# A change to a kernel

A Trainium2 kernel in raw Bass. Each change is traced through the code before it is run; then its result is given, and at the end why.

## The inputs

From the reference program:

~~~python
D_MODEL = 1024
BATCH = 1
SEQ = 256
DEPTH = 1
HEAD_DIM = 64
W_BR = D_MODEL // 2
N_BRANCH = 3
H_A = W_BR // HEAD_DIM
MOBA_BLOCK = 256
MOBA_TOPK = 3
MOBA_QCHUNK = 32
DIL_PAIRS = ((128, 1), (512, 4), (2048, 16))
N_DIL = len(DIL_PAIRS)
H_B = W_BR // HEAD_DIM
DIL_QCHUNK = 64
H_C = W_BR // HEAD_DIM
KV_C = 2
SWA_WINDOW = 128
N_BUCKETS = 32
REL_MAX_DIST = 2048
H_TOT = H_A + N_DIL * H_B + H_C
OFF_A = 0
OFF_B = H_A
OFF_C = H_A + N_DIL * H_B
EPS = 1e-6
NEG_INF = -1e30
SPLIT_SIZES = ([W_BR] * 4
               + [N_DIL * W_BR] * 3 + [W_BR]
               + [W_BR, KV_C * HEAD_DIM, KV_C * HEAD_DIM, W_BR]
               + [N_BRANCH * D_MODEL])
C_IN = int(sum(SPLIT_SIZES))
SPLIT_POINTS = [int(v) for v in np.cumsum(SPLIT_SIZES)[:-1]]
D_MIX = D_MODEL
ATTN_HEADS = (D_MIX // 2) // HEAD_DIM
ATTN_DIM = ATTN_HEADS * HEAD_DIM
CONV_DIM = D_MIX - ATTN_DIM
CONV_K = 3
IDX_HEADS = 8
IDX_DIM = 64
IDX_SCALE = (IDX_DIM ** -0.5) * (IDX_HEADS ** -0.5)
def setup_inputs(seed=0):
    out = dict(first_inputs(seed))
    for name, value in second_inputs(seed + 1).items():
        if name != "x":
            out[name + "_2"] = value
    return out
def setup_inputs(seed=0):
    import zlib
    import numpy as np
    out = dict(_drawn_inputs(seed))
    spreads = {}
    factors = {'ln_g': 3.984,
     'qk_g': 5.259,
     'sinks': 56.136,
     'norm1_g_2': 8.825,
     'q_norm_g_2': 64.0,
     'k_norm_g_2': 64.0,
     'kidx_norm_g_2': 48.888,
     'norm2_g_2': 8.0,
     'w_router_2': 3.931,
     'router_bias_2': 8.0,
     'w1_2': 3.971,
     'w3_2': 3.718,
     'w2_2': 3.7,
     'ws1_2': 3.541,
     'ws3_2': 3.36,
     'ws2_2': 3.353}
    for name, (base, spread) in spreads.items():
        noise = np.random.default_rng([zlib.crc32(name.encode()), seed]).standard_normal(out[name].shape)
        drawn = base * np.exp(spread * noise) if base else spread * noise
        out[name] = __import__('jax').numpy.asarray(drawn.astype(out[name].dtype))
    for name, factor in factors.items():
        out[name] = (out[name] * factor).astype(out[name].dtype)
    return out
~~~

## The kernel

This version passes the check below. Parts that the changes do not touch are left out, as marked.

~~~python
import math
import numpy as np
import concourse.bass as bass
from concourse import mybir
from contextlib import ExitStack
F32 = mybir.dt.float32
F32R = mybir.dt.float32r
I32 = mybir.dt.int32
ALU = mybir.AluOpType
ACT = mybir.ActivationFunctionType
AX = mybir.AxisListType
P = 128
TOK = 256
NT = TOK // P
DM = 1024
KT = DM // P
HD = 64
W_BR = 512
WK = W_BR // P
EPS = 1e-6
# ... lines 21 to 24 left out
FT = ED // P
TOP_KEYS = 64
TOPK_STEPS = 1 + 2 * TOP_KEYS // 8 + 2
SCALE = HD ** -0.5
# ... lines 29 to 31 left out
NREL_PAD = 384
CH = 512
N_ADA = 6 * DM // CH
C_ID, C_CAUS, C_FREQ, C_TRI, C_IOTA, C_THR_ROW = 0, 128, 384, 392, 520, 648
C_COL, C_EXP, C_THR, C_N = 776, 777, 778, 779
FAR = 1000.0
CHUNKS = (
    [("q", 0, 512, 0), ("k", 512, 512, 0), ("v", 1024, 512, 0), ("silu", 1536, 512, 0)]
    + [("q", 2048 + 512 * g, 512, 4 + 4 * g) for g in range(3)]
    + [("k", 3584 + 512 * g, 512, 4 + 4 * g) for g in range(3)]
    + [("v", 5120 + 512 * g, 512, 512 + 512 * g) for g in range(3)]
    + [("silu", 6656, 512, 1)]
# ... lines 44 to 46 left out
CHUNKS2 = [("qi", 3072, 512, 16), ("kiwi", 3584, 72, 24), ("q2", 1536, 512, 0), ("k2", 2048, 512, 8),
           ("v2", 2560, 512, 0), ("xc", 0, 512, 0), ("cg", 1024, 512, 0), ("bg", 512, 512, 0)]
N_QP, N_KP = 20, 18
V_COLS = 512 + 1536 + 128
def units_of(n):
    b, h = n // 8, n % 8
    if b == 0:
        return [(h // 2, h // 2, h % 2, 64 * h, h)]
    if b == 1:
# ... lines 56 to 80 stand in the diff
        if it[0] in SPLIT_OF and (SPLIT_OF[it[0]], it[1]) not in jobs:
            jobs.append((SPLIT_OF[it[0]], it[1]))
    s = []
    for it in steps:
        s.append(it)
        if it[0] == "start":
# ... lines 87 to 148 stand in the diff
    groups = [[("proj2", c, t)] for c in (0, 1, 2, 3, 5, 4, 6, 7) for t in range(NT)]
    take(2)
    s.append(("angles",))
# ... lines 152 to 158 left out
    take(1)
    s.extend(("topk", t) for t in range(NT))
    s.append(("rope", 1))
# ... lines 162 to 168 stand in the diff
            s += [("flip", n - 2), ("flip", n - 1)]
        take(1)
    s += [("flip", 30), ("flip", 31)] + [("value", n) for n in range(28, 32)] + [("mix_conv",), ("turn_branch", 3)]
# ... lines 172 to 175 left out
SCHEDULE = make_schedule()
RING = 2
JOBS, JOB = [], {}
LAST_STEP, FIRST_AT, LAST_AT = {}, {}, {}
# ... lines 180 to 186 stand in the diff
        if _key not in JOB:
            JOB[_key] = len(JOBS)
            FIRST_AT[len(JOBS)] = _at
            JOBS.append(_key)
        LAST_STEP[JOB[_key]] = _it
# ... lines 192 to 204 stand in the diff
UNIT = {ng: u for u, ng in enumerate(UNITS)}
N_BIAS = sum(n < 24 for n, _ in UNITS)
BIAS_SLOTS = 5
# ... lines 208 to 223 left out
NORMED = [it for it in BANKED if (it[0] == "proj" and CHUNKS[it[1]][0] in ("q", "k", "kv"))
          or (it[0] == "proj2" and CHUNKS2[it[1]][0] in ("q2", "k2", "kiwi"))]
NTH_NORM = {it: n for n, it in enumerate(NORMED)}
# ... lines 227 to 230 left out
BODY = 4
# ... lines 232 to 234 left out
NV = 2 * N_EXP
MAX_WORK = N_EXP + TOK * 8 // (P + 1)
def build(nc, a, out):
    ctx = ExitStack()
    with ctx:
        def sb(name, shape, dt=F32, stack=ctx):
            return stack.enter_context(nc.sbuf_tensor(name, shape, dt))
        sems = {}
        def S(name):
            if name not in sems:
                sems[name] = ctx.enter_context(nc.semaphore(name))
            return sems[name]
        ctx.enter_context(nc.allow_non_contiguous_dma(reason="small vectors onto partitions"))
        rel_dram = nc.dram_tensor("rel_rows", (40, NREL_PAD), F32, kind="Internal").ap()
# ... lines 249 to 257 left out
        g2 = sb("g2", [P, 3, HD])
        half_neg = sb("half_neg", [P, 8])
        c_col = sb("c_col", [P, 3, KT])
# ... lines 261 to 271 stand in the diff
        w_parts = [sb(f"w_{z}", [P, KT, CH], F32R, attention) for z in ("hi", "lo")]
        a_parts = [sb(f"a_{z}", [P, KT, TOK], F32R, attention) for z in ("hi", "lo")]
        ada_acc = sb("ada_acc", [P, 2, CH], F32, attention)
        sq = sb("squares", [P, CH], F32, attention)
        L = sb("logits", [P, 2, 3, 386], F32, attention)
        PT = sb("probsT", [P, 2, 3, 384], F32, attention)
        xn = PT[:, :, :, :].rearrange("p a g n -> p (a g n)")[:, 0:DM]
        spare = L[:, :, :, :].rearrange("p a g n -> p (a g n)")
        hot, relmask, relrow = spare[0:32, 0:384], spare[0:40, 384:768], spare[0:40, 768:1152]
# ... lines 281 to 284 left out
        bias = sb("bias", [P, BIAS_SLOTS, 256], F32, first)
        kT = sb("kT", [P, N_KP, TOK], F32, first)
        V = sb("V", [P, NT, V_COLS], F32, first)
        O = sb("O", [P, 2, NT, W_BR], F32, first)
        OT = sb("OT", [P, WK, TOK], F32, first)
        G = sb("merged", [P, NT, DM], F32, first)
# ... lines 291 to 331 left out
        order = sb("order", [NV, NV], F32, routing)
# ... lines 333 to 342 left out
        R = sb("rows2", [P, NT, 26, HD], F32, mixer)
# ... lines 344 to 348 left out
        score = sb("score", [P, 384], F32, mixer)
# ... lines 350 to 370 left out
        bank = [ctx.enter_context(nc.psum_tensor(f"bank{i}", [P, 512], F32)) for i in range(8)]
        proj_b, score_b, flip_b, value_b, turn_b = bank[0:2], bank[2:4], bank[4:6], bank[6], bank[7]
# ... lines 373 to 378 left out
        def view(j, kind):
            if kind == "down":
                return ring[:, (j + RING_OFFSET) % RING, 0:DOWN].rearrange("p (f n) -> p f n", f=FT)
            slot = ring[:, (j + RING_OFFSET) % RING, :]
            if kind == "k8":
                return slot.rearrange("p (k n) -> p k n", k=KT)
            if kind == "k4":
                return slot.rearrange("p (k n) -> p k n", k=WK)
            if kind == "kiwi":
                return slot[:, 0:KT * 72].rearrange("p (k n) -> p k n", k=KT)
            if kind == "kv":
                return slot[:, 0:KT * 256].rearrange("p (k n) -> p k n", k=KT)
            assert kind == "up"
            return slot.rearrange("p (m k n) -> p m k n", m=2, k=KT)
        def split_kind(name, arg):
            w = {"w_in": CHUNKS, "w_in_2": CHUNKS2}[name][arg][2] if name in ("w_in", "w_in_2") else CH
            return {CH: "k8", 256: "kv", 72: "kiwi"}[w], w
# ... lines 396 to 409 stand in the diff
            eng.wait_ge(S(f"ring_loaded_{j % RING}"), 16 * (2 if JOBS[j][0] == "shared_up" else 1)
                        + 16 * sum(1 for i in range(j % RING, j, RING)))
        @block.sync
        def _(sp):
            d_rows = "(p k) n -> p k n"
            def load(j):
                kind, arg = JOBS[j][0], JOBS[j][1:]
# ... lines 417 to 425 stand in the diff
                if kind == "w_in":
                    _, c0, w, _ = CHUNKS[arg[0]]
                    src = a["w_in"][0].rearrange(d_rows, k=KT)[:, :, c0:c0 + w]
                    sp.dma_start(view(j, "kv" if w == 256 else "k8"), src).then_inc(done, 16)
                elif kind == "w_in_2":
# ... lines 431 to 439 stand in the diff
                elif kind == "w_out":
                    src = a["w_out"][0].rearrange("(k p) n -> p k n", p=P)[:, :, CH * arg[0]:CH * arg[0] + CH]
                    sp.dma_start(view(j, "k8"), src).then_inc(done, 16)
                elif kind == "w_out_2":
                    src = a["w_out_2"][0].rearrange("(k p) n -> p k n", p=P)[:, :, CH * arg[0]:CH * arg[0] + CH]
                    sp.dma_start(view(j, "k8"), src).then_inc(done, 16)
                elif kind == "shared_up":
                    for m, name in enumerate(("ws1_2", "ws3_2")):
                        sp.dma_start(view(j, "up")[:, m], a[name][0].rearrange(d_rows, k=KT)).then_inc(done, 16)
# ... lines 449 to 479 stand in the diff
            sp.wait_ge(S("rows_turned"), 1)
# ... lines 481 to 520 left out
        def _(gp):
# ... lines 522 to 534 stand in the diff
            for it in RESULTS:
# ... lines 536 to 542 stand in the diff
                    gp.dma_start(relmask, a["c_mask"]).then_inc(small, 16)
                    gp.dma_start(tabT[:, :], a["rel_bias"].rearrange("h b -> b h")).then_inc(small, 16)
                    for i, name in ((1, "norm1_g_2"), (2, "norm2_g_2")):
                        gp.dma_start(ln_g[:, i, :], a[name][0].rearrange("(p k) -> p k", k=KT)).then_inc(small, 16)
                    gp.dma_start(c_col[:, 0, :], a["c_2"][0].rearrange("(p k) -> p k", k=KT)).then_inc(small, 16)
# ... lines 548 to 563 left out
                if it[0] == "split" and it[1:3] == POOL_SPLIT:
                    _, name, arg, p = it
                    kind, w = split_kind(name, arg)
                    gp.wait_ge(S("w_hi"), PIECES * SPLITS.index(POOL_SPLIT) + p + 1)
                    gp.tensor_tensor(w_parts[1][:, 2 * p:2 * p + 2, 0:w], view(JOB[POOL_SPLIT], kind)[:, 2 * p:2 * p + 2, :],
                                     w_parts[0][:, 2 * p:2 * p + 2, 0:w].bitcast(F32), ALU.subtract)\
# ... lines 570 to 576 stand in the diff
                        gp.tensor_scalar(pcol[:, :, NT + 2 * t + 1], consts[:, C_COL:C_COL + 1].to_broadcast([P, NV]),
                                         float(t * P), None, ALU.add).then_inc(S("token_columns"), 1)
# ... lines 579 to 616 left out
        def _(act):
            def x_square(x, t, nth):
# ... lines 619 to 625 stand in the diff
                        n = 2 * t + q
# ... lines 627 to 633 left out
            for it in RESULTS:
# ... lines 635 to 763 left out
                if it[0] == "index":
                    h = it[1]
                    act.wait_ge(S("index_product"), h + 1)
# ... lines 767 to 773 stand in the diff
                    i = HEADS.index(n)
                    act.wait_ge(S("maxed"), 2 * i + 2)
# ... lines 776 to 783 stand in the diff
                    i = HEADS.index(n)
# ... lines 785 to 792 stand in the diff
                    act.activation(rexp[:, :, :, :], rarg[:, :, :, :], ACT.Exp).then_inc(S("router_exp"), 1)
            for t in range(NT):
                for q in range(2):
                    act.wait_ge(S("h2_turned"), 2 * t + q + 1)
                    act.activation(h2[:, t, q * CH:(q + 1) * CH], bank[2 * t + q][:, :], ACT.Copy).then_inc(S("h2_copied"), 1)
# ... lines 798 to 841 left out
        def _(dve):
            n_scaled = 0
# ... lines 844 to 850 stand in the diff
            n_gt = 0
            for it in RESULTS:
# ... lines 853 to 932 left out
                if it == ("turn_branch", 3):
                    for t in range(NT):
                        dve.wait_ge(S("a_hi"), 14 + t + 1)
# ... lines 936 to 941 stand in the diff
                    ps = proj_b[n % 2]
                    free = S(f"bank_free_{n % 2}")
                    if it in NTH_NORM:
# ... lines 945 to 973 stand in the diff
                        dve.wait_ge(S("bank_full"), n + 1)
                        dve.tensor_copy(R[:, t, dst:dst + 8, :], ps[:, :].rearrange("p (h d) -> p h d", d=HD))\
# ... lines 976 to 1036 left out
                if kind0 == "out2":
# ... lines 1038 to 1041 left out
                    dve.wait_ge(S("bank_full"), n + 1)
                    dve.tensor_tensor(tmp, proj_b[n % 2][:, :], gate_bc[:, 0, hf * CH:hf * CH + CH], ALU.mult)\
                       .then_inc(S("mix_step"), 1)
                    dve.wait_ge(S("mix_step"), 2 * hf + t + 1)
# ... lines 1046 to 1056 stand in the diff
                            dve.wait_ge(S("c_step"), 3)
# ... lines 1058 to 1064 stand in the diff
                    c = it[1]
                    s, hf = c // 2, c % 2
                    k = TURN[it]
                    dve.wait_ge(S("turned"), k + 1)
# ... lines 1069 to 1078 left out
                if kind0 in ("score", "score_rest"):
                    n = it[1]
                    i = HEADS.index(n)
                    ng = len(units_of(n)) if n < 24 else 1
                    sink = 1 if 16 <= n < 24 else 0
# ... lines 1084 to 1092 stand in the diff
                            back = bias[:, u % BIAS_SLOTS, ::-1]
                            add = [back[:, P:2 * P], back]
                        else:
                            dve.wait_ge(S("selmask_ready"), 1)
                            add = [selmask[:, 0:P], selmask[:, P:3 * P]]
# ... lines 1098 to 1101 left out
                if kind0 == "score_rest":
                    if sink:
                        h = n - 16
                        for t in range(NT):
                            at = (P, 3 * P + 1)[t]
# ... lines 1107 to 1124 stand in the diff
                    dve.wait_ge(S("rden_ready"), i + 1)
                    for t in range(NT):
                        dve.wait_ge(S("value_product"), 2 * i + 2)
                        ps = value_of(n, t)
                        if n < 24:
                            o = O[:, n // 8 % 2, t, HD * (n % 8):HD * (n % 8) + HD]
# ... lines 1131 to 1141 stand in the diff
                    def chain(ins):
# ... lines 1143 to 1348 left out
        def _(pe):
# ... lines 1350 to 1356 left out
            def use_bank(n):
                if n >= 2:
                    bank_taken(pe, n - 2)
                return proj_b[n % 2]
            for it in SCHEDULE:
# ... lines 1362 to 1365 left out
                if kind0 in ("start", "norm"):
                    base = {("start",): 0, ("norm", 0): NT, ("norm", 1): 2 * NT}[it]
                    for t in range(NT):
                        pe.wait_ge(S("x_scaled"), base + t + 1)
                        for q in range(2):
# ... lines 1371 to 1375 left out
                            mm.then_inc(S("turned"), 1)
                if kind0 == "small":
# ... lines 1378 to 1390 stand in the diff
                            pe.wait_ge(S("turn_free"), TURN["turn_merged", 1, 1] + 1)
                        if kind0 == "proj2":
                            pe.wait_ge(S("a_lo"), 8)
                        if kind0 == "out2":
                            pe.wait_ge(S("a_lo"), 10)
                            pe.wait_ge(S("turn_free"), TURN["turn_branch", 3, 1] + 1)
# ... lines 1397 to 1403 stand in the diff
                                start, stop = (k == 0 and z == 0), (k == KT - 1 and z == 2)
# ... lines 1405 to 1407 left out
                                else:
                                    mm = pe.matmul(ps[:, 0:w], a_parts[za][:, k, t * P:(t + 1) * P],
# ... lines 1410 to 1416 stand in the diff
                    _, i, hf, t = it
                    j = JOB["w_branch", i]
# ... lines 1419 to 1692 left out
    sq = np.zeros((P, C_N), np.float32)
# ... lines 1694 to 1706 left out
    for row in range(40):
# ... lines 1708 to 1725 left out
    for name, value in given.items():
# ... lines 1727 to 1733 left out
~~~

## The check

Each version is built for the chip and then run in the instruction-level simulator with its race detector on. The run must end, and the outputs must be finite and agree with the reference within bounds. A version can fail by a data race, a semaphore race, a deadlock, NaN or inf, wrong values, a read of memory that it has not written, or a refusal by the build. The simulator fills memory that was never written with NaN and refuses most reads of bytes that still belong to an earlier tile.

## Change 1, to the kernel above

~~~diff
--- before.py
+++ after.py
@@ -56,25 +56,104 @@
         return [(4 + 4 * g + h // 2, 4 + 4 * g + h // 2, h % 2, 512 + 512 * g + 64 * h, 8 + 8 * g + h)
                 for g in range(3)]
     return [(16 + h // 2, 16 + h // 4, h % 2, 2048 + 64 * (h // 4), 32 + h)]
-FILL = [3] * 4 + [2] * 4 + [2, 1, 2] + [2, 2, 2, 1, 1] + [0, 2, 1, 1, 1, 1, 1, 0]
-SUMS = {n: 4 for n in range(1, 11)} | {16: 8}
 POOL_SPLIT = ("w_in_2", 4)
 SPLIT_OF = {"proj": "w_in", "out1": "w_out", "proj2": "w_in_2", "out2": "w_out_2"}
 PIECES = KT // 2
-def fill_groups():
-    groups, pending = [], None
+def first_order():
     chunks = [2, 3, 0, 1] + [c for c, ch in enumerate(CHUNKS) if c > 3 and ch[0] != "gate"]
+    steps = []
     for c in chunks:
         for t in range(NT):
-            groups.append([("proj", c, t)] + ([pending] if pending else []))
-            pending = ("turn", c, t) if CHUNKS[c][0] in ("q", "k", "kv") else None
+            steps += [("half", "proj", c, t), ("proj", c, t)]
     for i in range(3):
         for hf in range(2):
             for t in range(NT):
-                groups.append([("proj", len(chunks) + 2 * i + hf, t)])
-            for t in range(NT):
-                groups.append([("branch", i, hf, t)])
-    return groups
+                steps += [("half", "proj", len(chunks) + 2 * i + hf, t), ("proj", len(chunks) + 2 * i + hf, t)]
+            steps += [("branch", i, hf, t) for t in range(NT)]
+    return steps
+N_PIECES = N_ADA * KT // 2
+def first_block():
+    PE_US = {"half": 2.7, "proj": 2.7, "turn": 0.45, "score": 1.0, "score_rest": 1.0, "flip": 0.35, "value": 0.75,
+             "turn_branch": 1.6, "branch": 3.8, "ada_out": 1.0}
+    s, end, now = [], {}, 0.0
+    main = first_order()
+    turned = [it for it in main if it[0] == "proj" and CHUNKS[it[1]][0] in ("q", "k", "kv")]
+    last_turn = last_score = last_flip = last_value = -99.0
+    queue = {"scale": [("scale_rows",) + it for it in turned], "turn": [("turn",) + it[1:] for it in turned],
+             "exp": [("exp", n) for n in range(24)], "value": [], "flip": [("flip", n) for n in range(24)],
+             "score": [], "ada": [("ada", q // 4, q % 4) for q in range(N_PIECES)],
+             "ada_out": [("ada_out", c) for c in range(N_ADA)]}
+    for n in range(24):
+        queue["score"] += [("score", n), ("score_rest", n)]
+        queue["value"].append(("value", n))
+        if n % 8 == 7:
+            queue["value"].append(("turn_branch", n // 8))
+    def after(it, lag):
+        return end[it] + lag if it in end else math.inf
+    def ready(it):
+        kind = it[0]
+        if kind == "scale_rows":
+            return after(it[1:], SCALE_LAG)
+        if kind == "turn":
+            return max(after(("scale_rows", "proj") + it[1:], TURN_LAG), last_turn + BANK_LAG)
+        if kind == "score":
+            n = it[1]
+            need = {0: 1, 8: 9, 16: 15}.get(n)
+            at = last_score + UNIT_EVERY[n // 8]
+            return max(at, after(("turn", need, 1), 2.5)) if need else at
+        if kind == "score_rest":
+            return after(("score", it[1]), 0.0 if len(units_of(it[1])) == 1 else 3.0)
+        if kind == "exp":
+            return after(("score_rest", it[1]), 3.0 if len(units_of(it[1])) == 1 else 4.0)
+        if kind == "flip":
+            return after(("exp", it[1]), 4.0 if len(units_of(it[1])) == 1 else 5.0)
+        if kind == "value":
+            n = it[1]
+            need = {0: ("proj", 3, 1), 8: ("proj", 12, 1), 16: ("proj", 15, 1)}.get(n)
+            at = max(after(("flip", n), 3.0 if len(units_of(n)) == 1 else 4.0), last_value + 3.0)
+            return max(at, after(need, 4.0)) if need else at
+        if kind == "turn_branch":
+            at = max(after(("value", 8 * it[1] + 7), 5.0), last_turn + BANK_LAG)
+            return max(at, after(("branch", it[1] - 1, 1, 1), 0.5)) if it[1] else at
+        if kind == "ada":
+            return ADA_FROM + ADA_EVERY * (4 * it[1] + it[2])
+        if kind == "ada_out":
+            return max(after(("ada", it[1], 3), 7.0), last_turn + BANK_LAG)
+        if kind == "branch":
+            return after(("turn_branch", it[1]), 2.0)
+        return 0.0
+    order = ("scale", "turn", "exp", "value", "flip", "score", "ada", "ada_out")
+    while main or any(queue.values()):
+        if len(main) == len(first_order()) - 8 and ("small",) not in s:
+            s.append(("small",))
+        it = next((queue[k][0] for k in order if queue[k] and ready(queue[k][0]) <= now), None)
+        if it:
+            for k in order:
+                if queue[k] and queue[k][0] == it:
+                    queue[k].pop(0)
+        elif main and ready(main[0]) <= now:
+            it = main.pop(0)
+        else:
+            now = min([ready(queue[k][0]) for k in order if queue[k]] + [ready(it) for it in main[:1]])
+            continue
+        s.append(it)
+        us = PE_US.get(it[0], 0.0)
+        if it[0] in ("flip", "value"):
+            us *= len(units_of(it[1]))
+        if it[0] in ("score", "score_rest"):
+            us = {"score": min(2, len(units_of(it[1]))), "score_rest": max(0, len(units_of(it[1])) - 2)}[it[0]]
+        now += us
+        end[it] = now
+        if it[0] in ("turn", "turn_branch", "ada_out"):
+            last_turn = now
+        if it[0] == "score":
+            last_score = now
+        if it[0] == "value":
+            last_value = now
+    return s
+SCALE_LAG, TURN_LAG, BANK_LAG = 4.5, 2.5, 3.0
+UNIT_EVERY = (9.0, 15.0, 6.0)
+ADA_FROM, ADA_EVERY = 30.0, 6.5
 def with_splits(steps):
     jobs = []
     for it in steps:
@@ -87,62 +166,30 @@
             s += [("split",) + jobs[0] + (p,) for p in range(PIECES)]
         if it in (("norm", 0), ("value", 31)):
             s += held
-        if it[0] not in SPLIT_OF and it[0] != "branch":
+        main = it[1:] if it[0] == "half" else it
+        if main[0] not in SPLIT_OF and it[0] != "branch":
             continue
         nxt = None
-        last_gate = it[0] == "proj" and CHUNKS[it[1]][0] == "gate" and CHUNKS[it[1]][3] % (2 * CH) == CH
-        if (it[0] in SPLIT_OF and it[-1] == NT - 1 and not last_gate) or (it[0] == "branch" and it[2:] == (1, 1)):
-            job = ("w_in", len(CHUNKS) - 5 + 2 * it[1]) if it[0] == "branch" else (SPLIT_OF[it[0]], it[1])
-            at = jobs.index(job)
+        if main[0] in SPLIT_OF and main[-1] == NT - 1:
+            at = jobs.index((SPLIT_OF[main[0]], main[1]))
             nxt = jobs[at + 1] if at + 1 < len(jobs) else None
-        ahead = {("out1", 1, 1): PIECES // 2, ("proj2", 7, 1): 0}.get(it, PIECES)
         if nxt:
-            s += [("split",) + nxt + (p,) for p in range(ahead)]
-        s.append(("drain",) + it)
-        if nxt and ahead < PIECES:
-            held = [("split",) + nxt + (p,) for p in range(ahead, PIECES)]
+            lo, hi = (0, PIECES // 2) if it[0] == "half" else (PIECES // 2 if ("half",) + main in steps else 0, PIECES)
+            ahead = {("out1", 1, 1): PIECES // 2, ("proj2", 7, 1): 0}.get(it, hi)
+            s += [("split",) + nxt + (p,) for p in range(lo, ahead)]
+            if ahead < hi:
+                held = [("split",) + nxt + (p,) for p in range(ahead, hi)]
+        if it[0] != "half":
+            s.append(("drain",) + it)
+        if it[0] == "proj2" and CHUNKS2[it[1]][0] in ("q2", "k2", "kiwi"):
+            s.append(("scale_rows",) + it)
     return s
 def make_schedule():
-    s = [("start",)]
-    groups = fill_groups()
+    s = [("start",)] + first_block()
     def take(k):
         for _ in range(k):
             if groups:
                 s.extend(groups.pop(0))
-    take(4)
-    s.append(("small",))
-    ada = [("ada", c, part) for c in range(N_ADA) for part in range(KT // 2)]
-    def modulation(k):
-        for _ in range(k):
-            if ada:
-                _, c, part = ada.pop(0)
-                s.append(("ada", c, part))
-                if part == 2 and c:
-                    s.append(("ada_out", c - 1))
-    take(5)
-    def head(n, k, m=0):
-        s.append(("score", n))
-        take(1 if k > 0 else 0)
-        modulation(m - m // 2)
-        s.append(("score_rest", n))
-        if n % 24 >= 2:
-            s.append(("value", n - 2))
-        take(1 if k > 1 else 0)
-        modulation(m // 2)
-        if n % 24:
-            s.append(("flip", n - 1))
-        if n in (9, 17):
-            s.append(("turn_branch", n // 8 - 1))
-        take(k - 2)
-    for n in range(24):
-        head(n, FILL[n], SUMS.get(n, 0))
-        if n == 17:
-            s.append(("ada_out", N_ADA - 1))
-    assert not ada
-    s += [("flip", 23), ("value", 22)]
-    take(2)
-    s += [("value", 23), ("turn_branch", 2)]
-    take(99)
     s.append(("turn_merged",))
     s.extend(("out1", hf, t) for hf in range(2) for t in range(NT))
     s.append(("norm", 0))
@@ -162,7 +209,7 @@
     take(4)
     s.append(("turn2", 1))
     for n in range(24, 32, 2):
-        s += [("score", n), ("score", n + 1), ("score_rest", n), ("score_rest", n + 1)]
+        s += [("score", n), ("score", n + 1), ("score_rest", n), ("exp", n), ("score_rest", n + 1), ("exp", n + 1)]
         if n > 26:
             s += [("value", n - 4), ("value", n - 3)]
         if n > 24:
@@ -180,7 +227,7 @@
 def weights_used(it):
     if it[0] == "split":
         return it[1], it[2]
-    return {"ada": ("w_ada", it[1]), "branch": ("w_branch", it[1])}[it[0]] if it[0] in ("ada", "branch") else None
+    return ("w_branch", it[1]) if it[0] == "branch" else None
 for _at, _it in enumerate(SCHEDULE):
     _key = weights_used(_it)
     if _key:
@@ -192,13 +239,14 @@
         LAST_AT[JOB[_key]] = _at
 for _j in FIRST_AT:
     assert _j < RING or FIRST_AT[_j] > LAST_AT[_j - RING], (JOBS[_j], JOBS[_j - RING])
-SPLITS = [k for k in JOBS if k[0] not in ("w_ada", "w_branch")]
+SPLITS = [k for k in JOBS if k[0] != "w_branch"]
 for _key in (("shared_up",), ("shared_down",)):
     JOB[_key] = len(JOBS)
     JOBS.append(_key)
 RING_OFFSET = -JOB["shared_up",] % RING
 BANKED = [it for it in SCHEDULE if it[0] in SPLIT_OF or it[0] == "branch"]
-RESULTS = [it[1:] if it[0] == "drain" else it for it in SCHEDULE if it[0] not in SPLIT_OF and it[0] != "branch"]
+RESULTS = [it[1:] if it[0] == "drain" else it for it in SCHEDULE if it[0] not in SPLIT_OF and it[0] not in ("branch", "half")]
+HALVED = {it[1:] for it in SCHEDULE if it[0] == "half"}
 USE = {it: n for n, it in enumerate(BANKED)}
 HEADS = [it[1] for it in SCHEDULE if it[0] == "score"]
 UNITS = [(n, g) for n in HEADS for g in range(len(units_of(n)) if n < 24 else 1)]
@@ -261,11 +309,11 @@
         b_ada = sb("b_ada_cols", [P, 6, KT])
         gate_bc = sb("gate_bc", [P, 2, DM])
         mod = sb("mod_cols", [P, 4, KT])
-        msum = sb("mean_squares", [P, 8])
-        rstd = sb("rstd", [P, 8])
-        nmax = sb("neg_max", [P, 4, 2])
-        den = sb("den", [P, 4, 2])
-        rden = sb("rden", [P, 4, 2])
+        msum = sb("mean_squares", [P, 3, 8])
+        rstd = sb("rstd", [P, 3, 8])
+        nmax = sb("neg_max", [P, 8, 2])
+        den = sb("den", [P, 8, 2])
+        rden = sb("rden", [P, 8, 2])
         qn = sb("qn", [P, 2, CH])
         attention = ExitStack()
         ring = sb("ring", [P, RING, 4096], F32, attention)
@@ -396,14 +444,18 @@
         def raw_up(buf, kh, m):
             return buf[:, UP // 2 * m:UP // 2 * (m + 1)].rearrange("p (k n) -> p k n", k=KT)[:, 4 * kh:4 * kh + 4, :]
         def logits_of(n):
-            h = n - 24
-            return L[:, n % 2] if n < 24 else L[:, h % 2, h // 2 % 2:h // 2 % 2 + 1]
+            return L[:, n % 2] if 8 <= n < 16 else L[:, n % 2, n // 2 % 3:n // 2 % 3 + 1]
         def value_of(n, t):
             at = 128 * (n % 2) + 64 * t
             return (value_b if n < 24 else rows_b[1 - n % 2])[:, at:at + 64]
         def probsT_of(n):
-            h = n - 24
-            return PT[:, n % 2] if n < 24 else PT[:, h % 2, h // 2 % 2:h // 2 % 2 + 1]
+            return PT[:, n % 2] if 8 <= n < 16 else PT[:, n % 2, n // 2 % 3:n // 2 % 3 + 1]
+        def prior_of(n):
+            shared = [m for m in HEADS[:HEADS.index(n)] if m % 2 == n % 2
+                      and (8 <= m < 16 or 8 <= n < 16 or m // 2 % 3 == n // 2 % 3)]
+            return shared[-1] if shared else None
+        def n_units(n):
+            return len(units_of(n)) if n < 24 else 1
         def bank_taken(eng, n):
             eng.wait_ge(S(f"bank_free_{n % 2}"), n // 2 + 1)
         def job_ready(eng, j):
@@ -417,9 +469,7 @@
                 done = S(f"ring_loaded_{j % RING}")
                 if j >= RING:
                     last = LAST_STEP.get(j - RING, ("none",))
-                    if last[0] == "ada":
-                        sp.wait_ge(S("ada_summed"), last[1] + 1)
-                    elif last[0] == "branch":
+                    if last[0] == "branch":
                         sp.wait_ge(S("bank_full"), USE[last] + 1)
                     elif last[0] == "split":
                         sp.wait_ge(S("w_lo"), PIECES * (SPLITS.index(last[1:3]) + 1))
@@ -431,9 +481,6 @@
                     _, c0, w, _ = CHUNKS2[arg[0]]
                     src = a["w_in_2"][0].rearrange(d_rows, k=KT)[:, :, c0:c0 + w]
                     sp.dma_start(view(j, "kiwi" if w == 72 else "k8"), src).then_inc(done, 16)
-                elif kind == "w_ada":
-                    src = a["w_ada_2"][0].rearrange(d_rows, k=KT)[:, :, CH * arg[0]:CH * arg[0] + CH]
-                    sp.dma_start(view(j, "k8"), src).then_inc(done, 16)
                 elif kind == "w_branch":
                     src = a["w_branch"][0, arg[0]].rearrange("(k p) n -> p k n", p=P)
                     sp.dma_start(view(j, "k4"), src).then_inc(done, 16)
@@ -449,31 +496,53 @@
                 else:
                     sp.dma_start(view(j, "down"), a["ws2_2"][0].rearrange("(p f) n -> p f n", f=FT))\
                       .then_inc(done, 16)
-            at = 0
+            def load_bias(u):
+                n, g = UNITS[u]
+                row = units_of(n)[g][4]
+                if u >= BIAS_SLOTS:
+                    sp.wait_ge(S("logits"), u - BIAS_SLOTS + 1)
+                src = bass.AP(rel_dram.tensor, row * NREL_PAD, [[1, P], [1, 2 * P]])
+                sp.dma_start(bias[:, u % BIAS_SLOTS, :], src).then_inc(S(f"bias_loaded_{u % BIAS_SLOTS}"), 16)
+            def load_ada(q):
+                if q >= 2:
+                    c, part = (q - 2) // 4, (q - 2) % 4
+                    if part < 3:
+                        sp.wait_ge(S("ada_step"), (KT - 1) * c + 2 * part + 2)
+                    else:
+                        sp.wait_ge(S("ada_summed"), c + 1)
+                else:
+                    sp.wait_ge(S("x_scaled"), NT)
+                c, part = q // 4, q % 4
+                src = a["w_ada_2"][0].rearrange(d_rows, k=KT)[:, 2 * part:2 * part + 2, CH * c:CH * c + CH]
+                sp.dma_start(G[:, q % 2, :].rearrange("p (k n) -> p k n", k=2), src).then_inc(S(f"ada_loaded_{q % 2}"), 16)
             for it in SCHEDULE:
                 if it[0] == "start":
                     for t in range(NT):
                         sp.dma_start(G[:, t, :], a["x"][0, t * P:(t + 1) * P, :]).then_inc(S(f"x_loaded_{t}"), 16)
+                    for j in range(RING):
+                        load(j)
+                if it[0] == "small":
+                    sp.wait_ge(S("rel_ready"), 1)
+                    sp.dma_start(rel_dram, relrow).then_inc(S("rel_stored"), 16)
+                    sp.wait_ge(S("rel_stored"), 16)
+                    for u in range(BIAS_SLOTS - 1):
+                        load_bias(u)
+                    load_ada(0)
                 if it == ("out1", 0, 0):
                     sp.wait_ge(S("scored"), N_BIAS)
                     for t in range(NT):
                         sp.dma_start(x[:, t, :], a["x"][0, t * P:(t + 1) * P, :]).then_inc(S(f"x_loaded_{t}"), 16)
-                if it[0] == "score" and it[1] < 24:
-                    for g, (_, _, _, _, row) in enumerate(units_of(it[1])):
-                        u = UNIT[it[1], g]
-                        if u == 0:
-                            sp.wait_ge(S("rel_ready"), 1)
-                            sp.dma_start(rel_dram, relrow).then_inc(S("rel_stored"), 16)
-                            sp.wait_ge(S("rel_stored"), 16)
-                        if u >= BIAS_SLOTS:
-                            sp.wait_ge(S("logits"), u - BIAS_SLOTS + 1)
-                        src = bass.AP(rel_dram.tensor, row * NREL_PAD, [[1, P], [1, 2 * P]])
-                        sp.dma_start(bias[:, u % BIAS_SLOTS, :], src).then_inc(S(f"bias_loaded_{u % BIAS_SLOTS}"), 16)
-                if weights_used(it) == JOBS[at]:
-                    load(at)
-                    at += 1
-            for j in range(at, len(JOBS)):
-                load(j)
+                if it[0] in ("score", "score_rest") and it[1] < 24:
+                    ng = n_units(it[1])
+                    for g in range(0 if it[0] == "score" else 2, min(2, ng) if it[0] == "score" else ng):
+                        u = UNIT[it[1], g] + BIAS_SLOTS - 1
+                        if u < N_BIAS:
+                            load_bias(u)
+                if it[0] == "ada" and 4 * it[1] + it[2] + 1 < N_PIECES:
+                    load_ada(4 * it[1] + it[2] + 1)
+                for j in LAST_STEP:
+                    if LAST_STEP[j] == it and j + RING < len(JOBS):
+                        load(j + RING)
             for t in range(NT):
                 sp.wait_ge(S("h2_copied"), 2 * t + 2)
                 sp.dma_start(h2_rows[t * P:(t + 1) * P, :], h2[:, t, :]).then_inc(S("h2_stored"), 16)
@@ -522,13 +591,13 @@
             gp.memset(half_neg[:, :], -0.5).then_inc(S("half_neg_set"), 1)
             gp.memset(ones[:, :], 1.0).then_inc(S("ones_set"), 1)
             gp.wait_ge(S("half_neg_set"), 1)
-            def inverse_root(width, count, ready, nth, done):
+            def inverse_root(z, width, count, ready, nth, done):
                 gp.wait_ge(S(ready), nth)
-                gp.tensor_scalar(msum[:, 0:width], msum[:, 0:width], 1.0 / count, EPS, ALU.mult, ALU.add)\
+                gp.tensor_scalar(msum[:, z, 0:width], msum[:, z, 0:width], 1.0 / count, EPS, ALU.mult, ALU.add)\
                   .then_inc(S("mean_eps"), 1)
                 inverse_root.n += 1
                 gp.wait_ge(S("mean_eps"), inverse_root.n)
-                gp.tensor_tensor(rstd[:, 0:width], msum[:, 0:width], half_neg[:, 0:width], ALU.pow)\
+                gp.tensor_tensor(rstd[:, z, 0:width], msum[:, z, 0:width], half_neg[:, 0:width], ALU.pow)\
                   .then_inc(S(done), 1)
             inverse_root.n = 0
             nx = 0
@@ -536,7 +605,7 @@
                 if it[0] in ("start", "norm"):
                     for t in range(NT):
                         nx += 1
-                        inverse_root(1, DM, "x_squared", nx, "x_rstd")
+                        inverse_root(2, 1, DM, "x_squared", nx, "x_rstd")
                 if it[0] == "start":
                     small = S("small_loaded")
                     gp.dma_start(hot, a["c_hot"]).then_inc(small, 16)
@@ -570,7 +639,10 @@
                       .then_inc(S("w_lo"), 1)
                 if it in NTH_NORM:
                     kind = CHUNKS[it[1]][0] if it[0] == "proj" else CHUNKS2[it[1]][0]
-                    inverse_root({"kv": 2, "kiwi": 1}.get(kind, 8), HD, "head_sums", NTH_NORM[it] + 1, "head_rstd")
+                    m = NTH_NORM[it]
+                    if m >= 2:
+                        gp.wait_ge(S("normed"), m - 1)
+                    inverse_root(m % 2, {"kv": 2, "kiwi": 1}.get(kind, 8), HD, "head_sums", m + 1, "head_rstd")
                 if it[0] == "router":
                     gp.wait_ge(S("consts_loaded"), 16)
                     for t in range(NT):
@@ -619,7 +691,7 @@
                 if nth >= 1:
                     act.wait_ge(S("x_rstd"), nth)
                     act.wait_ge(S("x_scaled"), nth)
-                act.activation(spare[:, 0:DM], x[:, t, :], ACT.Square, accum_out=msum[:, 0:1]).then_inc(S("x_squared"), 1)
+                act.activation(spare[:, 0:DM], x[:, t, :], ACT.Square, accum_out=msum[:, 2, 0:1]).then_inc(S("x_squared"), 1)
             def round_turned_x(it):
                 for t in range(NT):
                     for q in range(2):
@@ -767,7 +839,7 @@
                     if h >= 2:
                         act.wait_ge(S("index_added"), h - 1)
                     act.activation(relu[:, h % 2, :], score_b[h % 2][:, 0:384], ACT.Relu).then_inc(S("relu_done"), 1)
-                if it[0] == "score_rest":
+                if it[0] == "exp":
                     n = it[1]
                     ng = len(units_of(n)) if n < 24 else 1
                     sink = 1 if 16 <= n < 24 else 0
@@ -776,8 +848,8 @@
                     for t in range(NT):
                         lo, w = (0, P + sink) if t == 0 else (P + 1, 2 * P + sink)
                         v = logits_of(n)[:, 0:ng, lo:lo + w]
-                        act.activation(v, v, ACT.Exp, bias=nmax[:, i % 4, t:t + 1],
-                                       accum_out=den[:, i % 4, t:t + 1]).then_inc(S("probs"), 1)
+                        act.activation(v, v, ACT.Exp, bias=nmax[:, i % 8, t:t + 1],
+                                       accum_out=den[:, i % 8, t:t + 1]).then_inc(S("probs"), 1)
                 if it[0] == "flip":
                     n = it[1]
                     ng = len(units_of(n)) if n < 24 else 1
@@ -785,8 +857,8 @@
                     for g in range(ng):
                         u = UNIT[n, g]
                         act.wait_ge(S("flipped"), u + 1)
-                        if i >= 2:
-                            act.wait_ge(S("value_product"), 2 * (i - 1) if n < 24 else max(48, 2 * (i - 3)))
+                        if prior_of(n) is not None:
+                            act.wait_ge(S("value_product"), 2 * HEADS.index(prior_of(n)) + 2)
                         act.activation(probsT_of(n)[:, g, :], flip_b[u % 2][:, 0:384], ACT.Copy).then_inc(S("probsT"), 1)
                 if it[0] == "router":
                     act.wait_ge(S("router_args"), 2)
@@ -844,7 +916,7 @@
             def x_scale(x, t):
                 nonlocal n_scaled
                 dve.wait_ge(S("x_rstd"), n_scaled + 1)
-                dve.tensor_scalar(xn, x[:, t, :], rstd[:, 0:1], None, ALU.mult).then_inc(S("x_scaled"), 1)
+                dve.tensor_scalar(xn, x[:, t, :], rstd[:, 2, 0:1], None, ALU.mult).then_inc(S("x_scaled"), 1)
                 n_scaled += 1
             def bc(ap2, n):
                 return ap2.unsqueeze(2).to_broadcast([ap2.shape[0], ap2.shape[1], n])
@@ -936,6 +1008,29 @@
                         sl = (slice(None), slice(WK, 2 * WK), slice(t * P, (t + 1) * P))
                         dve.tensor_tensor(a_parts[1][sl], turn_b[:, :].rearrange("p (b n) -> p b n", b=4),
                                           a_parts[0][sl].bitcast(F32), ALU.subtract).then_inc(S("turn_free"), 1)
+                if kind0 == "scale_rows":
+                    m, t = NTH_NORM[it[1:]], it[3]
+                    kind, _, _, dst = (CHUNKS if it[1] == "proj" else CHUNKS2)[it[2]]
+                    nh = {"kv": 2, "kiwi": 1}.get(kind, 8)
+                    dve.wait_ge(S("head_rstd"), m + 1)
+                    r8 = bc(rstd[:, m % 2, 0:nh], HD)
+                    dve.wait_ge(S("rows_copied"), m + 1)
+                    if kind in ("q", "k"):
+                        o = qn[:, m % 2, :].rearrange("p (h d) -> p h d", d=HD)
+                        dve.tensor_tensor(o, o, r8, ALU.mult).then_inc(S("normed"), 1)
+                    elif kind == "kv":
+                        o = qn[:, m % 2, 0:256].rearrange("p (g c d) -> p g c d", g=2, c=2)
+                        heads = qn[:, m % 2, 256:384].rearrange("p (h d) -> p h d", d=HD)
+                        dve.tensor_tensor(o[:, :, 0, :], heads, r8, ALU.mult).then_inc(S("kv_step"), 1)
+                        dve.tensor_tensor(o[:, :, 1, :], heads, r8, ALU.mult).then_inc(S("normed"), 1)
+                    else:
+                        gi = {"q2": 0, "k2": 1, "kiwi": 2}[kind]
+                        o = R[:, t, dst:dst + nh, :]
+                        dve.tensor_tensor(o, o, r8, ALU.mult).then_inc(S("r2_step"), 1)
+                        n_gt += 1
+                        dve.wait_ge(S("r2_step"), n_gt)
+                        gains = g2[:, gi:gi + 1, :].to_broadcast([P, nh, HD])
+                        dve.tensor_tensor(o, o, gains, ALU.mult).then_inc(S("normed"), 1)
                 if kind0 in ("proj", "proj2"):
                     n, t = USE[it], it[2]
                     kind, _, w, dst = (CHUNKS if kind0 == "proj" else CHUNKS2)[it[1]]
@@ -945,29 +1040,10 @@
                         m = NTH_NORM[it]
                         nh = {"kv": 2, "kiwi": 1}.get(kind, 8)
                         dve.wait_ge(S("squared"), m + 1)
-                        if m >= 1:
-                            dve.wait_ge(S("head_rstd"), m)
-                        dve.tensor_reduce(msum[:, 0:nh], sq[:, 0:nh * HD].rearrange("p (h d) -> p h d", d=HD),
+                        if m >= 2:
+                            dve.wait_ge(S("head_rstd"), m - 1)
+                        dve.tensor_reduce(msum[:, m % 2, 0:nh], sq[:, 0:nh * HD].rearrange("p (h d) -> p h d", d=HD),
                                           AX.X, ALU.add).then_inc(S("head_sums"), 1)
-                        dve.wait_ge(S("head_rstd"), m + 1)
-                        r8 = bc(rstd[:, 0:nh], HD)
-                        dve.wait_ge(S("rows_copied"), m + 1)
-                        if kind in ("q", "k"):
-                            o = qn[:, m % 2, :].rearrange("p (h d) -> p h d", d=HD)
-                            dve.tensor_tensor(o, o, r8, ALU.mult).then_inc(S("normed"), 1)
-                        elif kind == "kv":
-                            o = qn[:, m % 2, 0:256].rearrange("p (g c d) -> p g c d", g=2, c=2)
-                            heads = qn[:, m % 2, 256:384].rearrange("p (h d) -> p h d", d=HD)
-                            dve.tensor_tensor(o[:, :, 0, :], heads, r8, ALU.mult).then_inc(S("kv_step"), 1)
-                            dve.tensor_tensor(o[:, :, 1, :], heads, r8, ALU.mult).then_inc(S("normed"), 1)
-                        else:
-                            gi = {"q2": 0, "k2": 1, "kiwi": 2}[kind]
-                            o = R[:, t, dst:dst + nh, :]
-                            dve.tensor_tensor(o, o, r8, ALU.mult).then_inc(S("r2_step"), 1)
-                            n_gt += 1
-                            dve.wait_ge(S("r2_step"), n_gt)
-                            gains = g2[:, gi:gi + 1, :].to_broadcast([P, nh, HD])
-                            dve.tensor_tensor(o, o, gains, ALU.mult).then_inc(S("normed"), 1)
                     elif kind in ("v", "v2", "xc"):
                         pass
                     elif kind == "qi":
@@ -1046,11 +1122,11 @@
                     dve.tensor_tensor(o, o, tmp, ALU.add).then_inc(S(f"bank_free_{n % 2}"), 1)
                 if kind0 == "ada":
                     _, c, part = it
-                    j = JOB["w_ada", c]
+                    q = 4 * c + part
                     o = ada_acc[:, c % 2, :]
-                    w = view(j, "k8")
+                    w = G[:, q % 2, :].rearrange("p (k n) -> p k n", k=2)
+                    dve.wait_ge(S(f"ada_loaded_{q % 2}"), 16 * (q // 2 + 1))
                     if part == 0:
-                        job_ready(dve, j)
                         if c >= 2:
                             dve.wait_ge(S("turned"), TURN["ada_out", c - 2] + 1)
                         if c == 0:
@@ -1058,7 +1134,7 @@
                         dve.tensor_scalar(o, w[:, 0], c_col[:, 1, 0:1], None, ALU.mult).then_inc(S("ada_step"), 1)
                     for k in range(max(1, 2 * part), 2 * part + 2):
                         dve.wait_ge(S("ada_step"), (KT - 1) * c + k)
-                        dve.scalar_tensor_tensor(out=o, in0=w[:, k], scalar=c_col[:, 1, k:k + 1], in1=o,
+                        dve.scalar_tensor_tensor(out=o, in0=w[:, k - 2 * part], scalar=c_col[:, 1, k:k + 1], in1=o,
                                                  op0=ALU.mult, op1=ALU.add)\
                            .then_inc(S("ada_step" if k < KT - 1 else "ada_summed"), 1)
                 if kind0 == "ada_out":
@@ -1084,9 +1160,9 @@
                     buf = logits_of(n)
                     for g in range(0 if kind0 == "score" else 2, min(2, ng) if kind0 == "score" else ng):
                         u = UNIT[n, g]
-                        if i >= 2 and g == 0:
-                            prior = HEADS[i - 2] if n < 24 else max(23, n - 4)
-                            dve.wait_ge(S("flipped"), UNIT[prior, 0] + (len(units_of(prior)) if prior < 24 else 1))
+                        prior = prior_of(n)
+                        if prior is not None and g == 0:
+                            dve.wait_ge(S("flipped"), UNIT[prior, 0] + n_units(prior))
                         dve.wait_ge(S("scored"), u + 1)
                         if n < 24:
                             dve.wait_ge(S(f"bias_loaded_{u % BIAS_SLOTS}"), 16 * (u // BIAS_SLOTS + 1))
@@ -1107,18 +1183,18 @@
                             dve.tensor_copy(buf[:, 0, at:at + 1], sinks[:, h:h + 1]).then_inc(S("sink_set"), 1)
                         dve.wait_ge(S("sink_set"), 2 * h + 2)
                     dve.wait_ge(S("logits"), UNIT[n, ng - 1] + 1)
-                    if i >= 2:
-                        dve.wait_ge(S("probs"), 2 * i - 2)
+                    if i >= 8:
+                        dve.wait_ge(S("probs"), 2 * i - 14)
                     for t in range(NT):
                         lo, w = (0, P + sink) if t == 0 else (P + 1, 2 * P + sink)
-                        dve.tensor_reduce(nmax[:, i % 4, t:t + 1], buf[:, 0:ng, lo:lo + w],
+                        dve.tensor_reduce(nmax[:, i % 8, t:t + 1], buf[:, 0:ng, lo:lo + w],
                                           AX.XY, ALU.max, negate=True).then_inc(S("maxed"), 1)
                 if kind0 == "flip":
                     i = HEADS.index(it[1])
                     dve.wait_ge(S("probs"), 2 * i + 2)
-                    if i >= 4:
-                        dve.wait_ge(S("valued"), 2 * i - 6)
-                    dve.reciprocal(rden[:, i % 4, :], den[:, i % 4, :]).then_inc(S("rden_ready"), 1)
+                    if i >= 8:
+                        dve.wait_ge(S("valued"), 2 * i - 14)
+                    dve.reciprocal(rden[:, i % 8, :], den[:, i % 8, :]).then_inc(S("rden_ready"), 1)
                 if kind0 == "value":
                     n = it[1]
                     i = HEADS.index(n)
@@ -1131,11 +1207,11 @@
                             if n % 8 == 0 and t == 0:
                                 c = [k for k, ch in enumerate(CHUNKS) if ch[0] == "silu"][n // 8]
                                 bank_taken(dve, USE["proj", c, 1])
-                            dve.scalar_tensor_tensor(out=o, in0=ps, scalar=rden[:, i % 4, t:t + 1], in1=o,
+                            dve.scalar_tensor_tensor(out=o, in0=ps, scalar=rden[:, i % 8, t:t + 1], in1=o,
                                                      op0=ALU.mult, op1=ALU.mult).then_inc(S("valued"), 1)
                         else:
                             o = O2[:, t, HD * (n - 24):HD * (n - 24) + HD]
-                            dve.tensor_scalar(o, ps, rden[:, i % 4, t:t + 1], None, ALU.mult).then_inc(S("valued"), 1)
+                            dve.tensor_scalar(o, ps, rden[:, i % 8, t:t + 1], None, ALU.mult).then_inc(S("valued"), 1)
                 if kind0 in ("angles", "rope"):
                     step = S(kind0 + "_step")
                     k = 6 * NT if it == ("rope", 1) else 0
@@ -1378,13 +1454,17 @@
                     pe.wait_ge(S("small_loaded"), 16 * N_SMALL)
                     pe.matmul(bank[6][0:40, 0:NREL_PAD], tabT[:, :], hot, start=True, stop=True)\
                       .then_inc(S("rel_product"), 1)
-                if kind0 in SPLIT_OF:
+                if kind0 in SPLIT_OF or kind0 == "half":
+                    first_half, it = kind0 == "half", it[1:] if kind0 == "half" else it
+                    kind0 = it[0]
                     name, arg, t = SPLIT_OF[kind0], it[1], it[2]
                     n = USE[it]
                     m = SPLITS.index((name, arg))
                     kind, w = split_kind(name, arg)
-                    ps = use_bank(n)
-                    if n == 0 or (t == 0 and arg == 0):
+                    begins = first_half or it not in HALVED
+                    ks = range(KT) if it not in HALVED else range(KT // 2) if first_half else range(KT // 2, KT)
+                    ps = use_bank(n) if begins else proj_b[n % 2]
+                    if begins and (n == 0 or (t == 0 and arg == 0)):
                         if kind0 == "proj":
                             pe.wait_ge(S("a_lo"), 4)
                         if kind0 == "out1":
@@ -1397,7 +1477,7 @@
                     conv = kind0 == "proj2" and CHUNKS2[arg][0] in ("xc", "cg", "bg")
                     for q in range(2 if conv else 1):
                         ct = 2 * t + q
-                        for k in range(KT):
+                        for k in ks:
                             if t == 0 and q == 0 and k % 2 == 0:
                                 pe.wait_ge(S("w_lo"), PIECES * m + k // 2 + 1)
                             for z, (za, zw) in enumerate(PASSES):
@@ -1410,7 +1490,10 @@
                                                    w_parts[zw][:, k, 0:w], start=start, stop=stop)
                             if t == 1 and q == int(conv) and k % 2 and k < KT - 1:
                                 mm.then_inc(S("w_used"), 1)
-                    mm.then_inc(S("bank_full"), 1)
+                    if not first_half:
+                        mm.then_inc(S("bank_full"), 1)
+                    if first_half:
+                        continue
                 if kind0 == "branch":
                     n = USE[it]
                     ps = use_bank(n)
~~~

### Trace

1. The diff, in order:
   - `first_order` and `first_block` replace `fill_groups`, `FILL`, `SUMS` and `head`. They fix the order of half/proj, scale_rows, turn, score, exp, flip, value, ada, ada_out and branch.
   - `with_splits` emits splits after a "half" and emits `("scale_rows",)` for proj2.
   - The second attention gets "exp" steps. `w_ada` leaves `JOBS`, the filter of `SPLITS` and the ring.
   - `msum` and `rstd` grow to `[P, 3, 8]`; `nmax`, `den` and `rden` to `[P, 8, 2]`.
   - `logits_of` and `probsT_of` use three lanes per parity; `prior_of` guards reuse.
   - SP gets `load_bias`, `load_ada` (into `G`, semaphores `ada_loaded_0/1`) and loads at `LAST_STEP`.
   - Pool's `inverse_root` takes a slot; ACT's exp moves to its own step; DVE gets `scale_rows`; PE runs half chains over k.

2. Ring order. Is `FIRST_AT[_j] > LAST_AT[_j - RING]` kept? At the end, jobs run g(i,0), g(i,1), w_branch i, g(i+1,0), g(i+1,1). g(i,1) is first split at the half of g(i,0), t=1, and w_branch i at branch (i,0,0). g(i+1,0) comes at the half of g(i,1), after all splits of g(i,1). g(i+1,1) comes at the half of g(i+1,0), after branch (i,1,1). Each first use follows the last use two jobs back, so the assertion holds.

3. PE halves. The half runs k=0..3 with `use_bank(n)`; the second takes `proj_b[n % 2]` with k=4..7. `start` is true only at k=0, z=0, and `stop` only at k=7, z=2. Steps between go to banks 2..7, so nothing clears the open group in banks 0 or 1. `bank_full` increments once, after the second half. `w_used` fires at k=1,3 in the half and k=5 in the second, three per chunk as before. This closes.

4. Norm slots. For m=2, DVE waits `head_rstd` >= 1 before rewriting `msum[:, 0]`, so Pool has consumed norm 0. Pool waits `normed` >= 1 before rewriting `rstd[:, 0]`, so scale_rows 0 has read it. The x path has slot 2. No overlap remains.

5. Softmax slots. `nmax[:, i % 8]` at i=8 waits `probs` >= 2, head 0's two exps; `rden` at i=8 waits `valued` >= 2, head 0's two outputs. `den` is rewritten by exp i=8; the relevant ACT wait is the one on `maxed`. `logits_of(n)` for n=6 has parity 0, lane 0, and `prior_of(6)` is 0. For n=8, which takes all lanes, the prior is 6, and in-order flips cover 2 and 4. n=10 follows 8. For n=16 (lane 2) the prior is 14. The `flipped` wait closes the logits and the `value_product` wait closes the probabilities.

6. Bias. `load_bias(u)` waits `logits` >= u-4; at score u it issues u+4 and waits `logits` >= u, all earlier units. Four are preloaded at "small" after `rel_stored`. No cycle appears.

7. The new tenant of `G`. `G` is `[P, NT, DM]`, "merged". Writers are x at start, now w_ada pieces, and, as the name and `("turn_merged",)` say, the gated branch sums. Piece q lands by
   `sp.dma_start(G[:, q % 2, :]...` with 2 × 512 = 1024 floats, a full row of one token tile. For q=0,1 the wait is `x_scaled` >= NT, so x has been read. For q=2, (c,part)=(0,0), wait `ada_step` >= 2: products k=0,1 of piece 0 are done. For q=5, the piece two back is q=3, part 3, and `ada_summed` >= 1 covers it. DVE's waits, 16·(q//2+1) per slot, match one DMA per slot visit. Among the pieces alone, reuse is ordered.

8. When does the last piece come relative to the first branch? Pieces: N_ADA = 6·1024/512 = 12, so N_PIECES = 48. `ready` for ada returns 30 + 6.5·q, so q=47 cannot be placed before now = 335.5. `("branch", 0, 0, 0)` stands in `main` after 17 non-gate chunks (16 is the C silu, since 14 is q and 15 kv) and one gate chunk: 18·2·5.4 = 194.4.

9. Side work that can delay that branch is bounded by its whole total. Turns: 20 · 0.45 = 9. Units number 8 + 24 + 8 = 40, so scores 40, flips 14, values 30. turn_branch 4.8, ada_out 12. The sum is 109.8. Before the first branch `main[0]` is always ready (0.0), so `now` never idles. `turn_branch` 0 follows value 7: score 0 needs turn (1,1), near 53, then about 11 per head puts it near 155, long before. Hence branch (0,0,0) is placed no later than about 194.4 + 110 = 305.

10. So at 305 the pieces placed are at most q=42 (30 + 273 = 303), and q=43..47 follow branch (0,0). Does any wait hold those loads behind, or the branch drain behind them? `load_ada(q)` waits only on `ada_step` or `ada_summed` of piece q-2. Taking the latest case, SP issues load 43 at step ada 42, once piece 41 is summed, into `G[:, 1, :]`. The drains of branch (0,0,0) and (0,0,1) sit after ada 42 and before ada 43 on the results order, and put columns 0..511 of the merged rows. Load 44 needs piece 42 only, which precedes these drains, and overwrites `G[:, 0, :]`.

11. The branch-drain lines are left out and untouched. The old `w_ada` stayed in `ring`, so those lines had no reason to wait on any ada semaphore, and `ada_loaded_0/1` are new names in changed lines only. The identity of the destination rests on the name "merged", its shape and `turn_merged`. The Trainium skill's DMA page states that the ordering available to a kernel author is the completion semaphore; in this latest case none orders load 43 or 44 against the merged rows that those two drains put. An earlier branch only adds more conflicting loads.

12. Besides the race, the data would be lost: pieces 44..47 overwrite partial sums of branch 0 that branch 1 adds to. That would give wrong values, but the detector meets the unordered DMA write against the drain's write first.

13. Weighing: ring order, halves, norm slots, head lanes and bias loads showed no fault in the printed lines. The `G` conflict follows from the schedule's own constants on every run, with a bound 30 short of 335.5. The only doubt is the unseen drain. The forecast is a data race on `G` between late w_ada loads and the first branch sums.

Verdict before the run: it fails with a data race (chance of passing: 10 in 100).

### Result

The version deadlocked.

~~~text
DeadlockException: Deadlock detected!
simulate(): machine quiescent with 15 timeline(s) still parked — deadlock:
  Core 0: DVE waits for ACT, ACT waits for DVE.
  The program has branches, so an instruction said to be still to come may never run.
  Core 0: DVE is stuck at I-2912 (TensorScalarPtr, kernel.py:1210): bank_free_1 (Sem155) is 13 and must be >= 14. ACT I-1652 (EventSemaphore, just before kernel.py:800) would add 1, but comes 26 instructions after I-1609, where ACT is stuck; 27 more instructions would add to it.
  Core 0: ACT is 
~~~

## Trying a fix

DVE stands at kernel.py:1210 with `bank_free_1` 13, needing 14; the ACT part of the message is cut. Fourteen means banked use 27: chunk 13, t=1, the second branch's silu, which `value` 8 requests through `bank_taken`. `first_block` admits value 8 after `("proj", 12, 1)`, one chunk early, so DVE can reach it before its own drain of that silu, a later step of DVE, which frees the bank. The added `need` line set this off. Value 16 has the same slip: its silu is chunk 16, not 15. A repair must order those values after their silus. Moving value 8 later makes reuse of logits and probabilities worth ordering likewise. Steps 8 to 10 find late pieces in `G`; these are placed before branch 0, with a PE wait.

~~~diff
--- before.py
+++ after.py
@@ -91,4 +91,6 @@
     def after(it, lag):
         return end[it] + lag if it in end else math.inf
+    def prior(n):
+        return n - 6 if n < 8 else n - 2 if n < 16 else max(n - 6, 14 + n % 2)
     def ready(it):
         kind = it[0]
@@ -101,4 +103,6 @@
             need = {0: 1, 8: 9, 16: 15}.get(n)
             at = last_score + UNIT_EVERY[n // 8]
+            if n >= 6:
+                at = max(at, after(("flip", prior(n)), 0.0))
             return max(at, after(("turn", need, 1), 2.5)) if need else at
         if kind == "score_rest":
@@ -107,8 +111,9 @@
             return after(("score_rest", it[1]), 3.0 if len(units_of(it[1])) == 1 else 4.0)
         if kind == "flip":
-            return after(("exp", it[1]), 4.0 if len(units_of(it[1])) == 1 else 5.0)
+            at = after(("exp", it[1]), 4.0 if len(units_of(it[1])) == 1 else 5.0)
+            return max(at, after(("value", prior(it[1])), 0.0)) if it[1] >= 6 else at
         if kind == "value":
             n = it[1]
-            need = {0: ("proj", 3, 1), 8: ("proj", 12, 1), 16: ("proj", 15, 1)}.get(n)
+            need = {0: ("proj", 3, 1), 8: ("proj", 13, 1), 16: ("proj", 16, 1)}.get(n)
             at = max(after(("flip", n), 3.0 if len(units_of(n)) == 1 else 4.0), last_value + 3.0)
             return max(at, after(need, 4.0)) if need else at
@@ -117,9 +122,10 @@
             return max(at, after(("branch", it[1] - 1, 1, 1), 0.5)) if it[1] else at
         if kind == "ada":
-            return ADA_FROM + ADA_EVERY * (4 * it[1] + it[2])
+            at = ADA_FROM + ADA_EVERY * (4 * it[1] + it[2])
+            return max(at, after(("ada_out", it[1] - 2), 0.0)) if it[1] >= 2 else at
         if kind == "ada_out":
             return max(after(("ada", it[1], 3), 7.0), last_turn + BANK_LAG)
         if kind == "branch":
-            return after(("turn_branch", it[1]), 2.0)
+            return max(after(("turn_branch", it[1]), 2.0), after(("ada", N_ADA - 1, 3), 0.0))
         return 0.0
     order = ("scale", "turn", "exp", "value", "flip", "score", "ada", "ada_out")
@@ -154,5 +160,5 @@
 SCALE_LAG, TURN_LAG, BANK_LAG = 4.5, 2.5, 3.0
 UNIT_EVERY = (9.0, 15.0, 6.0)
-ADA_FROM, ADA_EVERY = 30.0, 6.5
+ADA_FROM, ADA_EVERY = 30.0, 4.5
 def with_splits(steps):
     jobs = []
@@ -1497,4 +1503,5 @@
                 if kind0 == "branch":
                     n = USE[it]
+                    pe.wait_ge(S("ada_summed"), N_ADA)
                     ps = use_bank(n)
                     _, i, hf, t = it
~~~

Values 8 and 16 now follow the drains they wait for, so the reported wait can close. The added schedule edges point to earlier heads or to `ada_out` two chunks back, so no cycle is visible. All 48 pieces precede the first branch, and `bank_full` carries the `ada_summed` order to its drain. Unseen waits of ACT and PE, written for the old order, remain the main risk, together with a race that the deadlock hid. Chance of passing: 50 in 100.

The patched version passed the check.

The run confirms that the patched version completes the simulator check; it was not run on a chip. The corrected `need` entries cure the wait. The message is cut before it names what ACT waits for. The first branch gives up its overlap with `w_ada` pieces. The PE wait runs at each branch though the first would do, and no run tested the `prior`, `ada_out`, `ADA_EVERY` or `G` hunks alone. "point to earlier heads or to `ada_out` two chunks back" is incomplete: the branch edge points to `("ada", N_ADA - 1, 3)`, and the two values wait for `proj`.

## Why change 1 failed

A wait placed ahead of its producer deadlocks when the producer is itself a later step of the waiting engine, as here, or when the producer's engine must first wait for such a step. Placing the waiting step after the producer rules this out. For head 8 the producer is the `"silu"` entry `n // 8` in the value step, not the last V chunk. The two tokens of one chunk take 4 × 2.7 = 10.8 in the model, while 4.0 after chunk 12 was enough.

The old kernel kept this order by counting: 9 + 12 + 8 + 2 + 1 + 1 = 33 groups were taken before value 8, and 28 were needed. The Trainium skill's hang guide names unsatisfiable semaphore waits as a cause of hangs, so a chip would hang too (not run).

The trace in hindsight. No step set the `need` of `value` beside the value step's own wait. Step 5 checked lanes and softmax slots, and step 13 then cleared the head lanes, without matching that entry with `c = [k for k, ch in enumerate(CHUNKS) if ch[0] == "silu"][n // 8]`. Step 8 had even named chunk 16 as the C silu, which the entry for head 16 missed.

The `G` conflict of steps 7 to 12 was not reported, since the run stopped earlier. Its figures recount: 194.4 + 109.8 is about 304, against 335.5 for piece 47. The patched version rules the overlap out, given that the branch drain, whose lines are left out, waits for `bank_full`: the branch waits for the last piece, which may now come from 30 + 47 × 4.5 = 241.5. The finding was likely real, but no run shows it.

Step 12 said that the detector meets the race first, and step 13 that the unseen drain is the only doubt. Both were false: DVE stops at value 8, before any branch drain.

To carry over. When a schedule is generated from placement conditions, set each condition beside the semaphore wait of the step it places: the named producer should be the one, or come after the one, that the wait needs. Where it comes earlier, check that the needed producer is not itself a later step of the waiting engine, and that nothing up to it waits for such a step, directly or through another engine.
